# A change to a kernel

A Trainium2 kernel in raw Bass. Each change is traced through the code before it is run; then its result is given, and at the end why.

## The inputs

From the reference program:

~~~python
D_MODEL = 1024
BATCH = 1
SEQ = 256
DEPTH = 2
N_MEM = 256
XA_HEADS = 4
XA_HD = D_MODEL // XA_HEADS
W_A = D_MODEL
H_A = 8
HD_A = W_A // H_A
CONV_A = 4
C_RG = 8.0
W_B = D_MODEL // 2
POOL_WINDOWS = (2, 4, 8, 16)
G_B = len(POOL_WINDOWS)
HD_B = W_B // G_B
IN_AB = 2 * W_A + W_B
OUT_AB = W_A + W_B
CONV_C = 31
D_FF = 3 * D_MODEL
CONV_F = 3
EPS = 1e-6
N_EVEN = (DEPTH + 1) // 2
N_ODD = DEPTH // 2
DEPTH_2 = 1
HEAD_DIM = 64
BLOCK = 128
DIL_PATTERNS = ((128, 1), (512, 4), (2048, 16))
N_DIL_GROUPS = 3
DIL_HEADS_PER_GROUP = 8
DIL_HEADS = N_DIL_GROUPS * DIL_HEADS_PER_GROUP
DIL_WIDTH = DIL_HEADS * HEAD_DIM
DIL_MERGED = DIL_HEADS_PER_GROUP * HEAD_DIM
SWA_WINDOW = 128
SWA_Q_HEADS = 16
SWA_KV_HEADS = 2
SWA_Q_WIDTH = SWA_Q_HEADS * HEAD_DIM
SWA_KV_WIDTH = SWA_KV_HEADS * HEAD_DIM
IN_WIDTHS = (DIL_WIDTH, DIL_WIDTH, DIL_WIDTH, SWA_Q_WIDTH, SWA_KV_WIDTH, SWA_KV_WIDTH, D_MODEL, D_MODEL)
IN_WIDTH = sum(IN_WIDTHS)
MOE_GROUPS = 4
EXPERTS_PER_GROUP = 8
def setup_inputs(seed=0):
    out = dict(first_inputs(seed))
    for name, value in second_inputs(seed + 1).items():
        if name != "x":
            out[name + "_2"] = value
    return out
def setup_inputs(seed=0):
    import zlib
    import numpy as np
    out = dict(_drawn_inputs(seed))
    spreads = {}
    factors = {'a_gate_x_b': 8.0,
     'a_gate_a_b': 8.0,
     'c_norm': 8.501,
     'c_b_pw1': 14.597,
     'c_ln_b': 7.907,
     'c_b_pw2': 2.7,
     'xa_norm': 8.0,
     'xa_mem_norm': 6.512,
     'f_dw_b': 8.106,
     'b_group_2': 8.0,
     'b_router_2': 2.939,
     'c_dw_b': 8.0,
     'c_ln_g': 3.129}
    for name, (base, spread) in spreads.items():
        noise = np.random.default_rng([zlib.crc32(name.encode()), seed]).standard_normal(out[name].shape)
        drawn = base * np.exp(spread * noise) if base else spread * noise
        out[name] = __import__('jax').numpy.asarray(drawn.astype(out[name].dtype))
    for name, factor in factors.items():
        out[name] = (out[name] * factor).astype(out[name].dtype)
    return out
~~~

## The kernel

This version passes the check below. Parts that the changes do not touch are left out, as marked.

~~~python
from contextlib import ExitStack, contextmanager
import numpy as np
import concourse.bass as bass
from concourse import mybir
F32 = mybir.dt.float32
F32R = mybir.dt.float32r
ACT = mybir.ActivationFunctionType
ALU = mybir.AluOpType
AX = mybir.AxisListType
P = 128
T = 256
TT = T // P
D = 1024
KC = D // P
SLAB = 1024
EPS = 1e-6
NEG = -1e30
FF = 3 * D
FJ = FF // P
NE = 32
DE = 512
CAP = 64
PAIRS_E = NE // 2
EXPERT = 12
CONV_A, CONV_C, CONV_F = 4, 31, 3
# ... lines 26 to 35 left out
SPLIT = 4
AHEAD = 3
LEADS = ("xa0", "f0", "c", "xa1", "f1", "mix")
LEAD = 3
# ... lines 40 to 60 left out
USES, USE0 = [], {}
def _uses(name, who):
    USE0[name] = len(USES)
    USES.extend(who)
# ... lines 65 to 68 left out
def x_count(order, l, kind=None, h=0, qt=0):
    total = sum(X_PARTS[k] for k, _ in order)
    at = order.index((kind, h)) if kind else 0
# ... lines 72 to 79 left out
def heads_of(m):
    kind, i = HEADS2[m]
# ... lines 82 to 84 left out
FILLS = [[("win", n) for n in range(46 + 3 * m, 49 + 3 * m)] for m in range(4)]
FILLS += [[("win", n) for n in range(58, 62)], [("brd", 0), ("brd", 1)], [("brd", 2), ("brd", 3)]]
FILLS += [[("brs", 0), ("brs", 1)]] + [[("brs", n)] for n in range(2, 6)] + [[("brs", 6), ("brs", 7)]]
_uses("abin", "v" * 20)
_uses("gk", "aavvv" * 4)
# ... lines 90 to 102 stand in the diff
    return sum(1 for w in USES[:u + 1] if w == who)
NORMS = {n: i for i, n in enumerate(
    ["ab", "mem", "xa0", "f0", "c", "ln", "xa1", "f1", "mix", "final", "moe", "out"])}
def sq_no(name):
    return NORMS[name] - (NORMS[name] > NORMS["mix"])
# ... lines 108 to 125 left out
def k0_slab(j):
    return S0["gk"] + 3 * (j // 2) + 1 + j % 2
# ... lines 128 to 152 left out
def ffn0(name):
    return FJ * int(name[-1])
class At:
    def __init__(self, base, step=0, i=None):
        self.base, self.step, self.i = base, step, i
    def __add__(self, k):
        return At(self.base + k, self.step, self.i)
    def of(self, f):
        a = f(self.base)
        if self.i is None:
            return a
        return self.i * (f(self.base + self.step) - a) + a
class Program:
    def __init__(self, eng, chain):
        self.eng, self.chain, self.count, self.last, self.before = eng, chain, {}, None, []
    def done(self, ins, sem=None):
        sem = self.chain if sem is None else sem
        if self.last is not None:
            self.before = self.before[-1:] + [(self.last, self.count[self.last.name])]
        ins.then_inc(sem, 1)
        base, k = self.count.get(sem.name, (None, 0))
        self.count[sem.name] = (base, k + 1)
        self.last = sem
    def fence(self, back=0):
        if self.last is not None:
            sem, (base, k) = self.before[-back] if back else (self.last, self.count[self.last.name])
            self.eng.wait_ge(sem, k if base is None else base + k)
# ... lines 180 to 182 left out
        before = {s.name: self.count.get(s.name, (None, 0))[1] for s in raised}
# ... lines 184 to 192 left out
        self.last = last
def program(nc, stream, experts, cols_in, konst_in, masks_in, x_in, mem_in, router_in, out):
    ctx = ExitStack()
    with ctx:
        first_free = (nc.sbuf_base + 63) // 64 * 64
        def sb(name, where, at_kb, shape, dt=F32):
            return nc.alloc_sbuf_tensor_at(name, shape, dt, offset=first_free + OFF[where] + int(at_kb * KB))
        sems = {}
        def S(name):
            if name not in sems:
                sems[name] = ctx.enter_context(nc.semaphore(name))
            return sems[name]
        raw = sb("raw", "raw", 0, [P, RAW, SLAB])
# ... lines 206 to 216 stand in the diff
        mem1 = sb("mem_t1", "arena", 34, [P, KC, T])
        cols = sb("cols", "cols", 0, [P, NCOL])
        ident = sb("ident", "konst", 0, [P, P])
        inv = sb("inv_count", "konst", 0.5, [P, 4, T])
        masks = sb("masks", "konst", 0.5, [P, 4, 3 * P])
        q_t = sb("q_t", "arena", 0, [P, KC, T])
# ... lines 223 to 225 left out
        z = sb("z", "arena", 24, [P, 20, T])
        xr = sb("xr", "arena", 0, [P, KC, T])
        a_t = sb("a_t", "al", 0, [P, KC, T])
        pt = sb("pt", "arena", 24, [P, 2, TT, T])
        prob = sb("prob", "arena", 28, [P, 2, TT, T])
        hpad = sb("hpad", "arena", 24, [P, KC, T + CONV_C])
# ... lines 232 to 240 stand in the diff
        v2 = sb("v2", "arena", 33, [P, TT, 1664])
        gt = sb("gt", "mh", 0, [P, 16, T])
        sc = sb("sc", "raw", 24, [P, 2, 2, 3, 3 * P])
        pt2 = sb("pt2", "raw", 42, [P, 4, 3 * P])
        htok_hi = sb("h_by_token_hi", "mh", 0, [P, TT, D], F32R)
        htok_lo = sb("h_by_token_lo", "ml", 0, [P, TT, D], F32R)
        silu = sb("silu", "arena", 8, [P, DE])
# ... lines 248 to 255 left out
        xg = [sb(f"gathered{n}", "arena", (12, 33)[n], [P, KC, 4, CAP]) for n in range(2)]
# ... lines 257 to 292 left out
        most = sb("most", "konst", 3.375, [P, 1])
# ... lines 294 to 301 left out
        rstd_b = sb("rstd_b", "tmp", 5.5, [P, T])
# ... lines 303 to 313 left out
        pw = [ctx.enter_context(nc.psum_tensor(f"pw{n}", [P, 512], F32)) for n in range(4)]
# ... lines 315 to 319 left out
        def col(name, n=0, step=0, i=None):
            if i is None:
                return cols[:, C0[name] + n:C0[name] + n + 1]
            return cols[:, bass.ds(i * step + (C0[name] + n), 1)]
        raw_in = [S(f"raw_in{n}") for n in range(RAW)]
        moe_in = [S(f"moe_in{n}") for n in range(RING)]
        once_in = {n: S(f"once_in{n}") for n in ONCE}
# ... lines 327 to 332 stand in the diff
        parts_ready, col_full = S("mean_parts_ready"), S("mean_column_full")
        rstd_b_ready = S("rstd_spread")
        pair_hi, pair_lo = S("a_hi"), S("a_lo")
# ... lines 336 to 341 left out
        def wait_split(eng, s):
            if split_no(s.base) % 2 == 0:
                eng.wait_ge(w_lo_v, s.of(lambda n: split_no(n) // 2 + 1))
            else:
                eng.wait_ge(w_lo_p, s.of(lambda n: (split_no(n) + 1) // 2))
        def wait_raw(eng, s):
            eng.wait_ge(raw_in[slot_of(s.base)], s.of(lambda n: 16 * fills_of(n)))
        def wait_expert(eng, s):
            m = (s.base - S0["moe"]) // 2
            if m in ONCE:
                eng.wait_ge(once_in[m], 16)
            else:
                eng.wait_ge(moe_in[place_no(m)], 16 * (round_no(m) + 1))
# ... lines 355 to 361 stand in the diff
                eng.wait_ge(acc_full, (KC - 1) * ACCS[phase] + n + 1)
            else:
                wait_slab(eng, At(S0[phase] + dict(PHASES)[phase] - 1))
        def wait_new_x(eng, phase, c):
            eng.wait_ge(acc_out, KC * ACCS[phase] + c + 1)
# ... lines 367 to 407 left out
        def _(sp):
            def load(s, d=None):
# ... lines 410 to 418 left out
                src = stream[d.base] if d.i is None else \
                    stream[bass.ds(d.i * d.step + d.base, 1), :, :].rearrange("a p n -> (a p) n")
                sp.dma_start(raw[:, slot_of(b), :], src).then_inc(raw_in[slot_of(b)], 16)
# ... lines 422 to 425 left out
            def shift_out(lo, hi, dst, landed):
                n = T + CONV_C - TURNS + 1
                sp.wait_ge(S("glu_out"), hi)
                for turn in range(TURNS):
                    for b in range(P // 32):
                        sp.dma_start(dst[32 * turn:32 * turn + 32, :, b, :],
                                     hpad[32 * b:32 * b + 32, lo:hi, turn:turn + n]).then_inc(landed, 16)
# ... lines 433 to 436 left out
            for s in range((early + 6) * RAW, late * RAW):
# ... lines 438 to 441 left out
                if s == S0["k1"] + RAW + 1:
                    wait_slab(sp, At(S0["pw1"] + 15))
# ... lines 444 to 449 left out
            wait_emptied(sp, USE0["win"] + 16)
# ... lines 451 to 462 left out
            for s in range(SHORT1 - 2 * RAW, S0["moe"]):
# ... lines 464 to 471 left out
                if s == S0["brs"] + 2:
                    wait_slab(sp, At(S0["win"] + 61))
# ... lines 474 to 505 left out
        def _(act):
            A = Program(act, S("scalar_chain"))
            def split(s):
# ... lines 509 to 511 left out
                if S0["v1"] <= s.base < S0["v1"] + SPLIT:
                    wait_slab(act, s + -(SPLIT + CW))
                elif S0["q0"] <= s.base < S0["q0"] + SPLIT:
                    wait_slab(act, s + -(SPLIT + 12))
                elif s.base >= S0["gk"] + SPLIT:
                    wait_slab(act, s + -SPLIT)
# ... lines 518 to 544 left out
            def mem_hi(l, c):
                act.wait_ge(S("mem_normed"), KC * l + c + 1)
                src = mem1 if l else mem
# ... lines 548 to 551 left out
            for n in range(20):
# ... lines 553 to 556 left out
                if n + 1 in TAP_AT:
                    h = TAP_AT.index(n + 1)
                    wait_emptied(act, USE0["abin"] + 4 + h)
                    A.done(act.activation(xr[:, h, :], z[:, 8 + h, :], ACT.Identity, bias=col("a_conv_b", h),
                                          scale=col("a_conv_w", h * CONV_A + CONV_A - 1)), S("xr_first"))
# ... lines 562 to 568 left out
            for n in range(4):
# ... lines 570 to 573 left out
                for h in (2 * n, 2 * n + 1):
# ... lines 575 to 580 left out
                    A.done(act.activation(t[2 + h % 2][:], pw[u % 4][:, T:2 * T], ACT.Tanh, bias=hba[:, h:h + 1],
                                          scale=0.5), empty_a)
# ... lines 583 to 791 left out
            for j in range(4):
                act.wait_ge(S("h_turned"), j + 1)
                A.done(act.activation(htok_hi[:, j // 2, 512 * (j % 2):512 * (j % 2) + 512], pw[j][:, :], ACT.Copy,
                                      scale=rcol[:, j // 2:j // 2 + 1]), S("h_turned_hi"))
# ... lines 796 to 810 left out
            def y_hi(p, i, h):
# ... lines 812 to 816 left out
                bank = pw[2 + h] if p + 1 < PAIRS_E else pw[h]
# ... lines 818 to 825 left out
            def period(p, i):
# ... lines 827 to 836 left out
                wait_slab(act, At(gu_slab(p) + 15, 96 if i is not None else 0, i))
                if p:
                    act.wait_ge(S("hidden_done"), pp.of(lambda n: n))
# ... lines 840 to 866 left out
        def _(pool):
            G = Program(pool, S("pool_chain"))
            def split(s):
                if s.base >= S0["moe"] or unsplit(s.base) or split_no(s.base) % 2 == 0:
                    return
                pool.wait_ge(w_hi, s.of(lambda n: split_no(n) + 1))
# ... lines 873 to 886 left out
            for n in range(20):
# ... lines 888 to 891 left out
                if n in (7, 10, 13, 16):
                    g = (n - 7) // 3
                    wait_emptied(pool, USE0["abin"] + g)
                    src = z[:, 16 + g, :]
                    for j in range(g + 1):
                        d, dst = 1 << j, t[2 + j % 2][:]
# ... lines 898 to 900 left out
                        src = dst
# ... lines 902 to 919 left out
            def glu(name, J):
                base = S0[name]
                def step(j, i=None):
                    st = 12 if i is not None else 0
                    g = At(glu_slab(base, J, "g", j), st, i)
                    jj = At(j, 4 if i is not None else 0, i)
# ... lines 926 to 932 left out
                    pool.wait_ge(S("ffn_hid_hi"), (jj + 1).of(lambda n: n + ffn0(name)))
# ... lines 934 to 968 left out
        def _(dve):
            V = Program(dve, S("vector_chain"))
            def split(s):
                if s.base >= S0["moe"] or unsplit(s.base) or split_no(s.base) % 2 == 1:
                    return
                dve.wait_ge(w_hi, s.of(lambda n: split_no(n) + 1))
# ... lines 975 to 1001 left out
            def pair_lo_parts(pair, gain):
                for c in range(KC):
                    dve.wait_ge(pair_hi, KC * PAIRS[pair] + c + 1)
                    V.done(dve.scalar_tensor_tensor(al[:, c, :], x[:, c, :], gain_of(gain, c),
                                                    ah[:, c, :].bitcast(F32), ALU.mult, ALU.subtract), pair_lo)
            def take_sums(phase, bias=None, sums=acc_of):
                for c in range(KC):
# ... lines 1009 to 1014 left out
                    if bias is None:
                        ins = dve.tensor_tensor(x[:, c, :], sums(c), x[:, c, :], ALU.add)
                    else:
# ... lines 1018 to 1030 stand in the diff
                V.done(ins, empty_v)
            dve.memset(ones[:], 1.0).then_inc(S("ones"), 1)
            V.done(dve.memset(mhalf, -0.5), S("constants"))
            dve.wait_ge(S("cols_in"), 16)
# ... lines 1035 to 1070 left out
            def mem_lo(l, c):
                dve.wait_ge(S("m_hi"), KC * l + c + 1)
                src = mem1 if l else mem
                V.done(dve.scalar_tensor_tensor(ml[:, c, :], src[:, c, :], col(f"mem_norm{l}", c),
                                                mh[:, c, :].bitcast(F32), ALU.mult, ALU.subtract), S("m_lo"))
            def xr_taps(h):
                dve.wait_ge(S("xr_first"), h + 1)
                for k in range(1, CONV_A):
                    V.fence()
                    V.done(dve.scalar_tensor_tensor(xr[:, h, k:T], z[:, 8 + h, 0:T - k],
                                                    col("a_conv_w", h * CONV_A + CONV_A - 1 - k), xr[:, h, k:T],
# ... lines 1082 to 1088 stand in the diff
                if n == 1:
                    norm_spread("ab", rstd_b[:])
                if n == 6:
                    norm_diag("mem")
                for k in ([0, 1] if n == 1 else [n] if n else []):
                    col_out("abin", k, z[:, 16 + k if k < 4 else 4 + k if k < 12 else k - 12, :], by=rstd_b[:])
# ... lines 1095 to 1111 left out
            def v0_out(half):
                wait_slab(dve, At(S0["v0"] + 4 * half + 3))
                for q in range(TT):
                    if half:
                        V.done(dve.tensor_copy(v_m[:, q, 512:1024], pw[(USE0["v0"] + q) % 4][:, :]), empty_v)
# ... lines 1117 to 1177 left out
            def x_low(l, h):
                dve.wait_ge(S("cross_scalar"), x_count(X_ACT, l, "high", h))
# ... lines 1180 to 1210 left out
            def glu(name, J):
                base, l = S0[name], name[-1]
                def step(j, i=None):
                    st, st4 = (12, 4) if i is not None else (0, 0)
                    g = At(glu_slab(base, J, "g", j), st, i)
                    jj = At(j, st4, i)
# ... lines 1217 to 1232 left out
                    if j >= 1:
                        up(j, jj, g + 1, u + 1)
                    if j == J - 1:
# ... lines 1236 to 1272 stand in the diff
                        step(j, i)
                for j in range(rest, J):
                    step(j)
# ... lines 1276 to 1354 left out
            for n in range(46):
# ... lines 1356 to 1375 left out
                for k in ([0, 1, 2] if n == 2 else [n] if n > 2 else []):
# ... lines 1377 to 1382 left out
                    elif k < 44:
                        if k % 4 == 3:
                            b = (k - 32) // 4
                            wait_slab(dve, At(S0["win"] + k))
# ... lines 1387 to 1392 left out
                    elif k == 45:
                        wait_slab(dve, At(S0["win"] + 45))
# ... lines 1395 to 1398 left out
            def branch_out(phase, first, chunks=range(KC)):
                for c in chunks:
                    wait_acc(dve, phase, c)
                    V.done(dve.scalar_tensor_tensor(gt[:, first + c, :], gt[:, first + c, :], 1.0, acc_of(c),
                                                    ALU.add, ALU.mult), acc_out)
            dve.wait_ge(S("masks_in"), 16)
# ... lines 1405 to 1410 stand in the diff
                    split(At(S0[phase] + n + AHEAD))
            def masked(m, g):
                kind = HEADS2[m][0]
                dve.wait_ge(S("a2_scores"), before(m) + g + 1)
                if 2 <= m < 6:
                    dve.wait_ge(S("a2_turned"), before(m - 1))
                elif m >= 8:
# ... lines 1418 to 1520 left out
            f1, sel2, f2, both_picks = halves(104, 120), halves(120, 136), halves(136, 152), halves(152, 168)
# ... lines 1522 to 1547 left out
            def step(ins, sem=None):
                V.done(ins, sem)
# ... lines 1550 to 1593 left out
            def make_onehot(g):
                if g.base >= 2:
                    dve.wait_ge(S("slots_turned"), g.of(lambda n: 2 * n - 2))
# ... lines 1597 to 1620 left out
            def y_lo(pp, h, bank=2):
                dve.wait_ge(S("expert_out_hi"), pp.of(lambda n: 2 * n + h + 1))
# ... lines 1623 to 1625 left out
            def period(p, i):
# ... lines 1627 to 1632 left out
                dve.wait_ge(S("slots_turned_out"), (pp + 1).of(lambda n: n))
# ... lines 1634 to 1637 left out
                dve.wait_ge(S("silu"), (pp + 1).of(lambda n: n))
                if p:
                    dve.wait_ge(S("hidden_turned"), pp.of(lambda n: n))
                dve.wait_ge(S("slot_gates"), (pp + 1).of(lambda n: 2 * n))
# ... lines 1642 to 1673 left out
            for c in range(KC):
                V.done(dve.scalar_tensor_tensor(x[:, c, :], x[:, c, :], col("g_final", c), acc[0][:, T:2 * T],
                                                ALU.mult, ALU.mult), S("x_final"))
        @block.tensor
        def _(pe):
            def tile3(dst, s, n, hi, lo, start, stop, **kw):
                w = slice(n * P, n * P + P)
# ... lines 1681 to 1686 stand in the diff
                for c in range(KC):
                    pe.wait_ge(sq_ready, KC * sq_no(name) + max(c, 2 * bank + 1) + 1)
                    rows = slice(32 * (c % 4), 32 * (c % 4) + 32)
                    last = pe.matmul(acc[bank][rows, 0:T], ones[:, 0:32] if weights is None else weights[:, c, :],
                                     src[:, c, :], start=(c < 4), stop=(c >= 4),
                                     skip_group_check=True)
                last.then_inc(stat_full, 1)
            def norm_column(name, bank=0):
                pe.wait_ge(parts_ready, NORMS[name] + 1)
                for q in range(TT):
                    last = pe.matmul(acc[bank][:, q:q + 1], parts_of(name)[:, q * P:q * P + P], ones[:, 0:1], start=True, stop=True)
                last.then_inc(col_full, 1)
            def norm_spread(name, bank=0):
                pe.wait_ge(diag_ready, TT * spread_no(name))
                for q in range(TT):
# ... lines 1702 to 1733 stand in the diff
                    return w[:, (s0 + n) % SPLIT, k * P:k * P + P]
                def lows(n):
                    for k in range(KC):
                        if n == 0:
                            pe.wait_ge(pair_lo, KC * PAIRS[pair] + k + 1)
# ... lines 1739 to 1741 left out
                for n in range(LEAD):
                    wait_emptied(pe, u0 + n - 4)
                    wait_split(pe, At(s0 + n))
                    for k in range(KC):
                        if n == 0:
                            pe.wait_ge(pair_hi, KC * PAIRS[pair] + k + 1)
# ... lines 1748 to 1763 left out
            def spread_at(name):
                return lambda k: norm_spread(name) if k == 5 else None
            def row_slab(s, k, first, last, sums=acc_of, free=None):
                wait_split(pe, s)
                for n in range(KC):
                    if free:
                        free(n)
                    ins = tile3(sums(n), s, n, yh[:, k, :], yl[:, k, :], first and n % 2 == 0, last,
                                skip_group_check=True)
                    if last and n < KC - 1:
                        ins.then_inc(acc_full, 1)
                ins.then_inc(slab_done, 1)
# ... lines 1776 to 1783 left out
            def value_slab(s, kk, banks, hi, lo, between=None):
                wait_split(pe, s)
                slot = s.base % SPLIT
                for e in range(2):
                    k, w = 2 * kk + e, slice(e * 512, e * 512 + 512)
                    for q in range(TT):
                        dst, tk = banks[q][:, :], slice(q * P, q * P + P)
# ... lines 1791 to 1796 left out
            def values(s0, u0, hi, lo, half, hook=None, between=None):
                for q in range(TT):
                    wait_emptied(pe, u0 + 2 * half + q - 4)
# ... lines 1800 to 1809 left out
            def conv():
                pe.wait_ge(acc_out, KC * ACCS["pw2"])
                pe.wait_ge(rstd_b_ready, NORMS["c"] + 1)
                for c in range(KC):
# ... lines 1814 to 1819 left out
                    for j in range(STEPS):
                        for b in range(P // 32):
                            w = (j * 4 + b) * 32
                            ins = pe.matmul(conv_acc(c)[32 * b:32 * b + 32, 0:T], raw[:, slot_of(s.base), w:w + 32],
                                            shifted(c)[:, b, TURNS * j:TURNS * j + T], start=(j == 0),
                                            stop=(j == STEPS - 1), skip_group_check=True)
                    ins.then_inc(slab_done, 1)
# ... lines 1827 to 1839 left out
            def x_score(l, h):
                wait_emptied(pe, USE0[f"q{l}"] + 2 * h + 1)
# ... lines 1842 to 1858 left out
            def x_mix(l, h):
                u = USE0[f"x{l}"] + x_bank("mix", h)
                wait_emptied(pe, u - 4)
                wait_emptied(pe, USE0[f"x{l}"] + x_bank("turn", h) + 1)
# ... lines 1863 to 1878 left out
            def queries_hook(l):
                def hook(k):
                    if k + LEAD in (4, 6):
                        x_score(l, (k + LEAD) // 2 - 2)
                return hook
            def h_cols(h, dc):
# ... lines 1885 to 1896 stand in the diff
                def step(j, i=None):
                    st, st4 = (12, 4) if i is not None else (0, 0)
                    g, jj = At(glu_slab(base, J, "g", j), st, i), At(j, st4, i)
                    if j == 0:
# ... lines 1901 to 1910 stand in the diff
                            pe.wait_ge(rstd_b_ready, NORMS[name] + 1)
                        row(j - 2, jj + -2, g + 2)
                trips, rest = glu_steps(J)
# ... lines 1914 to 1949 left out
            for n in range(4):
# ... lines 1951 to 1958 left out
                    last.then_inc(S("gate_products"), 1)
                wait_emptied(pe, u + 2 - 4)
                pe.wait_ge(S("pooled"), n + 1)
# ... lines 1962 to 1968 stand in the diff
                if half:
                    for q in range(TT):
                        wait_emptied(pe, USE0["v0"] + q - 4)
                banks = [pw[(USE0["v0"] + q) % 4] if half else acc[2 + q] for q in range(TT)]
# ... lines 1973 to 1975 left out
            for n in range(12):
                s = At(S0["about"] + n)
                wait_raw(pe, s)
                if n < 4:
                    wait_emptied(pe, USE0["gk"] + 5 * n + 2)
                else:
                    pe.wait_ge(S("ya_ready"), n - 3)
                for c in range(KC):
                    last = tile1(acc_of(c), s, c, z[:, 16 + n, :] if n < 4 else xr[:, n - 4, :],
                                 n == 0 and c % 2 == 0, n == 11, skip_group_check=True)
                    if n == 11 and c < KC - 1:
                        last.then_inc(acc_full, 1)
# ... lines 1988 to 2002 stand in the diff
            row_phase("pw2", range(8), lambda k: pe.wait_ge(S("ln_lo"), k + 1), "ln")
            cross_layer(1)
            lead("win", "mix", "win")
# ... lines 2006 to 2017 stand in the diff
                wait_emptied(pe, u + q - 4)
                dst, slot, tk = pw[(u + q) % 4][:, 0:P], s.base % SPLIT, slice(q * P, q * P + P)
                for k in range(KC):
                    w = slice(k * P, k * P + P)
                    pe.matmul(dst, ah[:, k, tk], wh[:, slot, w], start=(k == 0), stop=False)
# ... lines 2023 to 2025 left out
            def fill(m, k, inside=None):
                for phase, n in FILLS[m][k:k + 1]:
                    if phase == "win":
                        s = At(S0["win"] + n)
                        wait_split(pe, s)
# ... lines 2031 to 2037 stand in the diff
            def branch_slab(phase, n, inside=None):
                if n == 0 and phase == "brd":
                    pe.wait_ge(acc_out, KC * ACCS[phase])
# ... lines 2041 to 2049 left out
            def scores(m, g):
                kind = HEADS2[m][0]
# ... lines 2052 to 2057 left out
                for qt in range(TT):
                    for e in range(2):
                        qc, kc, half = heads_at(kind, heads_of(m)[e], g)
                        last = pe.matmul(score_bank(m, g, e)[:, keys_of(qt)], q2[half:half + 64, qc, qt * P:qt * P + P],
                                         k2[half:half + 64, kc, 0:P * (qt + 1)], start=True, stop=True,
                                         skip_group_check=True)
                last.then_inc(S("a2_scores"), 1)
            def turn2(m, g):
# ... lines 2066 to 2069 left out
                else:
                    pe.wait_ge(S("attn2_lo"), m)
                    pe.wait_ge(S("gate_out"), 16)
# ... lines 2073 to 2077 left out
            def mix2(m, g):
                kind, G_ = HEADS2[m][0], groups(m)
# ... lines 2080 to 2089 left out
            drain(USE0["win"] + 41)
# ... lines 2091 to 2162 left out
            pe.matmul(acc[2][:, 0:TT * NE], until, chosen[:].rearrange("p q e -> p (q e)"), start=True, stop=False,
                      skip_group_check=True)
            pe.matmul(acc[2][:, NE:TT * NE], ones[:], chosen[:, 0, :], start=False, stop=True,
                      skip_group_check=True).then_inc(S("places"), 1)
            for q in range(TT):
                last = pe.matmul(acc[1][:, 0:NE], ones[:], chosen[:, q, :], start=(q == 0), stop=(q == 1),
                                 skip_group_check=True)
# ... lines 2170 to 2172 left out
            def gather_part(j, part, first, last):
                for n in range(2):
                    c = 2 * (j % 4) + n
                    for q in range(TT):
                        ins = pe.matmul(gather_bank(j)[:, n * T:n * T + T], part[:, q, c * P:c * P + P],
# ... lines 2178 to 2183 left out
            def both(s, stationary, bank, first, last):
                wait_expert(pe, s)
                for h in range(2):
                    for e in range(2):
                        rows = slice(CAP * e, CAP * e + CAP)
                        ins = pe.matmul(pw[bank + h][rows, :], stationary(e),
                                        expert_pair(s.base - S0["moe"])[:, e, 512 * h:512 * h + 512], start=first, stop=last,
                                        skip_group_check=True)
                        if h == 1:
                            ins.then_inc(slab_done, 1)
            def turn(p, bank=2):
                pe.wait_ge(S("hidden_done"), (p + 1).of(lambda n: n))
# ... lines 2196 to 2213 left out
            def scatter(p, i, chunks=range(KC)):
                pp = per_trip(p, i)
                ending = p == PAIRS_E - 1
                if not ending:
                    pe.wait_ge(S("expert_out_lo"), pp.of(lambda n: 2 * n + 2))
                pe.wait_ge(S("slots_turned_out"), (pp + 1).of(lambda n: n))
                for c in chunks:
                    if ending and c % 4 == 0:
                        pe.wait_ge(S("expert_out_lo"), 2 * p + 1 + c // 4)
                    for part in (ye_hi, ye_lo):
                        last = pe.matmul(acc_of(c), part[:, c * P:c * P + P], back[:, p % 2, :],
                                         start=False, stop=(p == PAIRS_E - 1 and part is ye_lo),
                                         skip_group_check=True)
# ... lines 2227 to 2230 left out
            def down_last(s0):
                for n in range(4):
                    wait_expert(pe, At(s0 + 2 * n))
                    for kk in range(2):
                        k = 2 * (n % 2) + kk
                        for e in range(2):
                            ins = pe.matmul(pw[n // 2][CAP * e:CAP * e + CAP, :], ht_last[:, k, CAP * e:CAP * e + CAP],
# ... lines 2238 to 2383 left out
    pw1 = _col_slabs(a["c_w_pw1"][0])
    pw1 = np.stack([pw1[:8], pw1[8:]], 1).reshape(16, P, SLAB)
    w2 = a["w_in_2"][0]
    at = np.cumsum([0, 1536, 1536, 1536, 1024, 128, 128, 1024, 1024])
    qd, kd, vd, qs, ks, vs, gd, gs = (w2[:, at[n]:at[n + 1]] for n in range(8))
    qs = qs.reshape(D, 2, 8, 64).transpose(0, 2, 1, 3).reshape(D, D)
    win = [_col_slabs(qd), _col_slabs(kd), _col_slabs(qs), _value_slabs(vd), _col_slabs(ks), _col_slabs(vs),
           _col_slabs(gd), _col_slabs(gs)]
# ... lines 2392 to 2396 left out
    both = np.concatenate([a["w_e_gate_2"][0], a["w_e_up_2"][0]], 2).reshape(NE, KC, P, SLAB)
# ... lines 2398 to 2459 left out
~~~

## The check

Each version is built for the chip and then run in the instruction-level simulator with its race detector on. The run must end, and the outputs must be finite and agree with the reference within bounds. A version can fail by a data race, a semaphore race, a deadlock, NaN or inf, wrong values, a read of memory that it has not written, or a refusal by the build. The simulator fills memory that was never written with NaN and refuses most reads of bytes that still belong to an earlier tile. The race detector takes semaphore waits and drains, with what follows from them, as order. Queue order serves between TensorE's matmuls and transposes, except in the row-tile case below; on another engine it does not order a compute instruction's write after an earlier compute instruction's read, whatever the distance. It also counts as data races, when nothing orders them, two engines on one PSUM bank and 32-partition quadrant, reads included; two matmuls from different row tiles of one tiling mode into one bank and quadrant; and two Pool instructions in which different Q7 cores both read or both write the same 16 partitions, the cores being counted from each operand's start partition. A wait on an engine's compute instruction covers its earlier compute instructions. Most reads of SBUF or PSUM bytes last written under another tensor's name are refused, padding included.

## Change 1, to the kernel above

~~~diff
--- before.py
+++ after.py
@@ -90,13 +90,13 @@
 _uses("v0", "vv")
 _uses("q0", "v" * 8)
 _uses("x0", "".join("aa" if k == "turn" else "v" for k, _ in X_PE if k != "score"))
-_uses("f0", "vv" * FJ)
+_uses("f0", "ch" * FJ)
 _uses("pw1", "v" * 16)
 _uses("k1", "v" * 8)
 _uses("v1", "v" * 4)
 _uses("q1", "v" * 8)
 _uses("x1", "".join("aa" if k == "turn" else "v" for k, _ in X_PE if k != "score"))
-_uses("f1", "vv" * FJ)
+_uses("f1", "ch" * FJ)
 _uses("win", "v" * (32 + 6 + 3))
 def emptied(u, who=None):
     who = who or USES[u]
@@ -206,11 +206,11 @@
         wh = sb("wh", "wh", 0, [P, SPLIT, SLAB], F32R)
         wl = sb("wl", "wl", 0, [P, SPLIT, SLAB], F32R)
         x = sb("x_res", "x", 0, [P, KC, T])
-        ah = sb("ah", "ah", 0, [P, KC, T], F32R)
-        al = sb("al", "al", 0, [P, KC, T], F32R)
+        a_pair = sb("a_pair", "ah", 0, [P, 2, KC, T], F32R)
+        ah, al = a_pair[:, 0, :, :], a_pair[:, 1, :, :]
         ax = sb("x_gained", "ah", 0, [P, KC, T])
-        mh = sb("mh", "mh", 0, [P, KC, T], F32R)
-        ml = sb("ml", "ml", 0, [P, KC, T], F32R)
+        m_pair = sb("m_pair", "mh", 0, [P, 2, KC, T], F32R)
+        mh, ml = m_pair[:, 0, :, :], m_pair[:, 1, :, :]
         yh = sb("yh", "yh", 0, [P, 12, T], F32R)
         yl = sb("yl", "yl", 0, [P, 12, T], F32R)
         mem = sb("mem_t", "arena", 16, [P, KC, T])
@@ -232,9 +232,7 @@
         shifted0 = sb("shifted0", "yh", 0, [P, EARLY_C, TURNS, T + CONV_C - TURNS + 1])
         shifted1 = sb("shifted1", "ah", 0, [P, KC - EARLY_C, TURNS, T + CONV_C - TURNS + 1])
         cv = sb("cv", "arena", 34, [P, KC, T])
-        gpad = sb("gpad", "arena", 24, [P, 2, T + 2])
         cf = sb("cf", "arena", 27, [P, 2, T])
-        uf = sb("uf", "arena", 29, [P, 2, T])
         hid = sb("hid", "arena", 31, [P, 2, T])
         q2 = sb("q2", "arena", 0, [P, 20, T])
         k2 = sb("k2", "arena", 20, [P, 13, T])
@@ -327,6 +325,7 @@
         w_hi, w_lo_v, w_lo_p = S("w_hi"), S("w_lo_vector"), S("w_lo_pool")
         slab_done, mm_done = S("slab_done"), S("products_done")
         empty_v, empty_a = S("bank_emptied_vector"), S("bank_emptied_scalar")
+        emptier = {"v": empty_v, "a": empty_a, "c": S("ffn_conv"), "h": S("ffn_hidden")}
         acc_full, acc_out = S("sum_full"), S("sum_taken")
         sq_ready, stat_full, ms_ready = S("squares"), S("sums_full"), S("mean_square")
         rstd_ready, diag_ready, bc_full = S("rstd_column"), S("diagonal"), S("spread_full")
@@ -355,7 +354,7 @@
         def wait_slab(eng, s):
             eng.wait_ge(slab_done, s.of(lambda n: n + 1))
         def wait_emptied(eng, u):
-            eng.wait_ge(empty_v if USES[u] == "v" else empty_a, emptied(u))
+            eng.wait_ge(emptier[USES[u]], emptied(u))
         def wait_acc(eng, phase, n):
             n |= 1
             if n < KC - 1:
@@ -1018,13 +1017,20 @@
                         ins = dve.scalar_tensor_tensor(x[:, c, :], acc_of(c), col(bias, c), x[:, c, :],
                                                        ALU.add, ALU.add)
                     V.done(ins, acc_out)
+            def low_added(bank, dst=None, sem=None):
+                V.done(dve.tensor_tensor(bank[:, 0:T] if dst is None else dst, bank[:, T:2 * T], bank[:, 0:T], ALU.add), sem)
+                if dst is None:
+                    V.fence()
             def col_out(name, n, dst, scale=None, by=None, slab=None):
                 u = USE0[name] + n
                 wait_slab(dve, At(S0[name] + (n if slab is None else slab)))
+                if by is None:
+                    low_added(pw[u % 4], dst, empty_v)
+                    return
+                if name in ("win", "pw1", "q0", "q1") and n >= LEAD:
+                    low_added(pw[u % 4])
                 b = pw[u % 4][:, 0:T]
-                if by is None:
-                    ins = dve.tensor_copy(dst, b)
-                elif scale is None:
+                if scale is None:
                     ins = dve.tensor_tensor(dst, b, by, ALU.mult)
                 else:
                     ins = dve.scalar_tensor_tensor(dst, b, scale, by, ALU.mult, ALU.mult)
@@ -1082,7 +1088,7 @@
                                                     ALU.mult, ALU.add), S("xr_ready") if k == CONV_A - 1 else None)
             def slab_out(s, u, dst):
                 wait_slab(dve, At(s))
-                V.done(dve.tensor_copy(dst, pw[u % 4][:, 0:T]), empty_v)
+                low_added(pw[u % 4], dst, empty_v)
             for n in range(20):
                 if n + AHEAD >= 20:
                     split(At(S0["abin"] + n + AHEAD))
@@ -1236,37 +1242,40 @@
                         dve.wait_ge(S("ffn_hid_lo"), j + 1 + ffn0(name))
                     if j != 1:
                         split(g + (2 + AHEAD))
-                def gate(j, jj, g, i):
-                    wait_slab(dve, g)
+                def gate(j, jj, s, i):
+                    wait_slab(dve, s)
                     V.fence()
-                    V.done(dve.tensor_tensor(gpad[:, j % 2, 2:T + 2], pw[(USE0[name] + 2 * j) % 4][:, 0:T],
-                                             rstd_b[:], ALU.mult), empty_v)
+                    bank = pw[(USE0[name] + 2 * j) % 4]
+                    g = bank[:, 0:T]
+                    if 2 * j >= LEAD:
+                        low_added(bank)
+                    V.done(dve.tensor_tensor(g, g, rstd_b[:], ALU.mult))
                     for k in range(CONV_F):
                         w = col(f"f_dw_w{l}", j * CONV_F + CONV_F - 1 - k, 4 * CONV_F, i)
                         V.fence()
                         if k == 0:
-                            V.done(dve.tensor_scalar(cf[:, j % 2, :], gpad[:, j % 2, 2:T + 2], w,
-                                                     col(f"f_dw_b{l}", j, 4, i), ALU.mult, ALU.add))
+                            V.done(dve.tensor_scalar(cf[:, j % 2, :], g, w, col(f"f_dw_b{l}", j, 4, i),
+                                                     ALU.mult, ALU.add))
                         else:
-                            V.done(dve.scalar_tensor_tensor(cf[:, j % 2, :], gpad[:, j % 2, 2 - k:T + 2 - k], w,
-                                                            cf[:, j % 2, :], ALU.mult, ALU.add),
+                            V.done(dve.scalar_tensor_tensor(cf[:, j % 2, k:T], g[:, 0:T - k], w, cf[:, j % 2, k:T],
+                                                            ALU.mult, ALU.add),
                                    S("ffn_conv") if k == CONV_F - 1 else None)
                 def up(j, jj, s, u):
                     wait_slab(dve, s)
                     if j >= 2:
                         dve.wait_ge(S("ffn_hid_lo"), (jj + -1).of(lambda n: n + ffn0(name)))
                     V.fence()
-                    V.done(dve.tensor_tensor(uf[:, j % 2, :], pw[u % 4][:, 0:T], rstd_b[:], ALU.mult), empty_v)
+                    if 2 * j + 1 >= LEAD:
+                        low_added(pw[u % 4])
+                    up_b = pw[u % 4][:, 0:T]
+                    V.done(dve.tensor_tensor(up_b, up_b, rstd_b[:], ALU.mult))
                     V.fence()
                     dve.wait_ge(S("ffn_act"), (jj + 1).of(lambda n: n + ffn0(name)))
-                    V.done(dve.tensor_tensor(hid[:, j % 2, :], cf[:, j % 2, :], uf[:, j % 2, :], ALU.mult),
-                           S("ffn_hidden"))
-                V.fence()
-                V.done(dve.memset(gpad[:, :, 0:2], 0.0))
+                    V.done(dve.tensor_tensor(hid[:, j % 2, :], up_b, cf[:, j % 2, :], ALU.mult), S("ffn_hidden"))
                 trips, rest = glu_steps(J)
                 for j in range(4):
                     step(j)
-                raised = {w_lo_v: 6, S("ffn_hidden"): 4, empty_v: 8, S("ffn_conv"): 4, S("vector_chain"): 8}
+                raised = {w_lo_v: 6, S("ffn_hidden"): 4, S("ffn_conv"): 4, S("vector_chain"): 24}
                 last = w_lo_v if glu_slab(base, J, "u", 7) % 2 == 0 else S("ffn_hidden")
                 with V.loop(trips, raised, last) as i:
                     for j in range(4, 8):
@@ -1405,6 +1414,7 @@
             def gate_out(m, k):
                 for phase, n in FILLS[m][k:k + 1]:
                     wait_slab(dve, At(S0["win"] + n))
+                    low_added(pw[3])
                     V.done(dve.tensor_tensor(gt[:, n - 46, :], pw[3][:, 0:T], rstd_b[:], ALU.mult), S("gate_out"))
             def ahead2(m, k):
                 for phase, n in FILLS[m][k:k + 1]:
@@ -1681,6 +1691,12 @@
                 pe.matmul(dst, wh[:, s.base % SPLIT, w], hi, start=start, stop=False, **kw)
                 pe.matmul(dst, wl[:, s.base % SPLIT, w], hi, start=False, stop=False, **kw)
                 return pe.matmul(dst, wh[:, s.base % SPLIT, w], lo, start=False, stop=stop, **kw)
+            def tile2(bank, s, n, pair, start, stop):
+                w = slice(n * P, n * P + P)
+                pe.matmul(bank[:, 0:2 * T], wh[:, s.base % SPLIT, w], pair, start=start, stop=False,
+                          skip_group_check=True)
+                return pe.matmul(bank[:, 0:T], wl[:, s.base % SPLIT, w], pair[:, 0, :], start=False, stop=stop,
+                                 skip_group_check=True)
             def tile1(dst, s, n, src, start, stop, **kw):
                 return pe.matmul(dst, raw[:, slot_of(s.base), n * P:n * P + P], src, start=start, stop=stop, **kw)
             def sq_sums(name, bank=0, weights=None, src=sq):
@@ -1702,32 +1718,32 @@
                     last = pe.matmul(acc[bank][:, T + q * P:T + q * P + P], ones[:], diag[:, q, :], start=True, stop=True)
                 last.then_inc(bc_full, 1)
             def drain(u):
-                for who, sem in (("v", empty_v), ("a", empty_a)):
+                for who, sem in emptier.items():
                     if u and emptied(u - 1, who):
                         pe.wait_ge(sem, emptied(u - 1, who))
-            def col_slab(s, u, hi, lo, wait_n=None, first_ready=None):
+            def col_slab(s, u, pair, wait_n=None, first_ready=None):
                 wait_split(pe, s)
                 if wait_n is not None:
                     pe.wait_ge(empty_v, wait_n)
                 for k in range(KC):
                     if first_ready is not None:
                         first_ready(k)
-                    last = tile3(pw[u % 4][:, 0:T], s, k, hi[:, k, :], lo[:, k, :], k == 0, k == KC - 1)
+                    last = tile2(pw[u % 4], s, k, pair[:, :, k, :], k == 0, k == KC - 1)
                 last.then_inc(slab_done, 1)
-            def col_phase(name, n, hi, lo, ready=None, hook=None, straight=None, s_off=0, u_off=0):
+            def col_phase(name, n, pair, ready=None, hook=None, straight=None, s_off=0, u_off=0):
                 s0, u0 = S0[name] + s_off, USE0[name] + u_off
                 straight = straight or (8 if n == 8 else 4)
                 v0 = emptied(u0 - 1, "v") if u0 else 0
                 for k in range(straight):
                     if u0 + k >= 4:
                         wait_emptied(pe, u0 + k - 4)
-                    col_slab(At(s0 + k), u0 + k, hi, lo, None, ready if k == 0 else None)
+                    col_slab(At(s0 + k), u0 + k, pair, None, ready if k == 0 else None)
                     if hook:
                         hook(k)
                 if n > straight:
                     with pe.Fori(0, (n - straight) // 4) as i:
                         for j in range(straight, straight + 4):
-                            col_slab(At(s0 + j, 4, i), u0 + j, hi, lo, i * 4 + (v0 + j - 3))
+                            col_slab(At(s0 + j, 4, i), u0 + j, pair, i * 4 + (v0 + j - 3))
             def lead(phase, name, pair):
                 s0, u0 = S0[phase], USE0[phase]
                 def w_at(w, n, k):
@@ -1885,12 +1901,11 @@
                 return slice(h * 256 + dc * P, h * 256 + dc * P + P)
             def glu(name, J):
                 base, u0 = S0[name], USE0[name]
-                v0 = emptied(u0 - 1, "v")
                 drain(u0)
                 def bank_free(j, jj, kind):
                     if j < 2:
                         return
-                    pe.wait_ge(empty_v, (jj + -2).of(lambda n: v0 + 2 * n + (1 if kind == "g" else 2)))
+                    pe.wait_ge(S("ffn_conv" if kind == "g" else "ffn_hidden"), (jj + -1).of(lambda n: n + ffn0(name)))
                 def row(j, jj, s, last=False):
                     pe.wait_ge(S("ffn_hid_lo"), (jj + 1).of(lambda n: n + ffn0(name)))
                     row_slab(s, j % 4, j == 0, last)
@@ -1901,10 +1916,10 @@
                         lead(name, name, name)
                     if j >= 2:
                         bank_free(j, jj, "g")
-                        col_slab(g, u0 + 2 * j, ah, al)
+                        col_slab(g, u0 + 2 * j, a_pair)
                         bank_free(j, jj, "u")
                     if j >= 1:
-                        col_slab(g + 1, u0 + 2 * j + 1, ah, al, None, spread_at(name) if j == 1 else None)
+                        col_slab(g + 1, u0 + 2 * j + 1, a_pair, None, spread_at(name) if j == 1 else None)
                     if j >= 2:
                         if j == 2:
                             pe.wait_ge(acc_out, KC * ACCS[name])
@@ -1962,7 +1977,7 @@
                 tile1(pw[(u + 2) % 4][:, 0:T], s, 4, z[:, 16 + n, :], True, True).then_inc(slab_done, 1)
                 for j in (2 * n, 2 * n + 1):
                     wait_emptied(pe, u + 3 + j % 2 - 4)
-                    col_slab(At(k0_slab(j)), u + 3 + j % 2, mh, ml, None,
+                    col_slab(At(k0_slab(j)), u + 3 + j % 2, m_pair, None,
                              None if j else lambda k: pe.wait_ge(S("m_lo"), k + 1))
             pe.wait_ge(rstd_b_ready, NORMS["mem"] + 1)
             for half in range(2):
@@ -1988,15 +2003,15 @@
                 last.then_inc(slab_done, 1)
             def cross_layer(l):
                 lead(f"q{l}", f"xa{l}", f"q{l}")
-                col_phase(f"q{l}", 8 - LEAD, ah, al, spread_at(f"xa{l}"), queries_hook(l), 8 - LEAD, LEAD, LEAD)
+                col_phase(f"q{l}", 8 - LEAD, a_pair, spread_at(f"xa{l}"), queries_hook(l), 8 - LEAD, LEAD, LEAD)
                 cross(l)
                 row_phase(f"wo{l}", range(8),
                           lambda k: wait_emptied(pe, USE0[f"x{l}"] + x_bank("mix", k // 2)), f"xa{l}")
                 glu(f"f{l}", FJ)
             cross_layer(0)
             lead("pw1", "c", "pw1")
-            col_phase("pw1", 16 - LEAD, ah, al, spread_at("c"), None, 5, LEAD, LEAD)
-            col_phase("k1", 8, mh, ml, lambda k: pe.wait_ge(S("m_lo"), KC + k + 1))
+            col_phase("pw1", 16 - LEAD, a_pair, spread_at("c"), None, 5, LEAD, LEAD)
+            col_phase("k1", 8, m_pair, lambda k: pe.wait_ge(S("m_lo"), KC + k + 1))
             conv()
             values(S0["v1"], USE0["v1"], mh, ml, 0, ln_hook, ln_column)
             values(S0["v1"], USE0["v1"], mh, ml, 1)
@@ -2006,12 +2021,12 @@
             def final_spread(k):
                 if k + LEAD == 6:
                     norm_spread("final")
-            col_phase("win", 32 - LEAD, ah, al, spread_at("mix"), final_spread, 5, LEAD, LEAD)
+            col_phase("win", 32 - LEAD, a_pair, spread_at("mix"), final_spread, 5, LEAD, LEAD)
             for b in range(3):
                 values(S0["win"] + 32 + 4 * b, USE0["win"] + 32 + 2 * b, ah, al, 0)
             s, u = At(S0["win"] + 44), USE0["win"] + 38
             wait_emptied(pe, u - 4)
-            col_slab(s, u, ah, al)
+            col_slab(s, u, a_pair)
             s, u = s + 1, u + 1
             wait_split(pe, s)
             for q in range(TT):
@@ -2031,7 +2046,7 @@
                         if n >= 47:
                             pe.wait_ge(S("gate_out"), n - 46)
                         for k in range(KC):
-                            last = tile3(pw[3][:, 0:T], s, k, ah[:, k, :], al[:, k, :], k == 0, k == KC - 1)
+                            last = tile2(pw[3], s, k, a_pair[:, :, k, :], k == 0, k == KC - 1)
                         last.then_inc(slab_done, 1)
                     else:
                         branch_slab(phase, n, inside)
~~~

### Trace

1. Hunks in order.
 - `USES`: `f0`, `f1` go from `"vv"` to `"ch"`.
 - Allocation: `a_pair` [P,2,KC,T] at "ah" and `m_pair` at "mh" replace `ah/al/mh/ml`. `gpad` and `uf` are gone.
 - `emptier` maps v, a, c, h to semaphores; `wait_emptied` uses it.
 - `low_added` is new on Vector; `col_out` and `slab_out` use it.
 - `gate` and `up` work in place in PSUM banks `pw[...]`. Loop counts `raised` change: `empty_v` dropped, `vector_chain` 8→24.
 - `gate_out` gains `low_added(pw[3])`.
 - Tensor: `tile2` writes `bank[:, 0:512]`. `drain`, `col_slab`, `col_phase`, `bank_free` and their callers follow.

2. Pair layout. `ah` covers KC*T*4 = 8 KiB per partition, so `al` is now at "ah" + 8 KiB. `OFF` is left out. `a_t` still sits at "al", and its neighbours are unaffected if "al" is 8 KiB after "ah". `gt` at "mh" is [P,16,T] = 16 KiB in the old code, and `htok_lo` is at "ml". Writes and matmul reads of hi and lo now share the name `a_pair`, so no cross-name read appears. The space total cannot be formed, but no new area is reserved if those offsets are adjacent.

3. `tile2` arithmetic. First matmul: stationary `wh`, moving `pair[:, :, k, :]` = 2×256 = 512 columns, output `bank[:, 0:512]` = 2048 bytes, exactly one bank. The partition step stays in dim 0, and the stride between hi and lo is an element step. Columns 0:T get wh·hi, columns T:2T get wh·lo. The second adds wl·hi to 0:T. At k=0 `start=True` is only on the first, which clears the bank and sets all 512 columns' bits; the second then accumulates. At k=7 everything is accumulated, and TensorE order carries the completion signal on `last`. The product wanted is the sum of both halves.

4. Who adds the halves, and where are they unwritten? `lead` keeps its three-product form as far as printed, for n = 0, 1, 2. With `by` given, `col_out` adds only for `n >= LEAD`; `gate` adds when `2*j >= 3`, so j ≥ 2; `up` adds when `2*j+1 >= 3`, so j ≥ 1. `lead` covers uses 0 (g0), 1 (u0), 2 (g1), so the conditions match. `abin` is absent from the name tuple and all its printed calls use `by=`. `k1` with `by=None` comes from `col_phase(... m_pair)` and has both halves. `slab_out`'s callers are left out; the printed k0 slabs use `col_slab`.

5. FFN bank release. At j=2 gate, the bank is (u0+4)%4, that of j=0. `bank_free` waits `ffn_conv` ≥ j-1 = 1 plus `ffn0`; `ffn_conv` is raised at k=2 of gate 0, the last reader of `g`. For "u", `ffn_hidden` ≥ 1, raised by the `hid` multiply, the last reader of `up_b`. For j=23 both are 22. For `f1`, `ffn0` = 24 and the counts carry on from 24. `emptied` for the next phase counts c and h in `USES`, 24 each, which agrees. This closes.

6. Loop counts. Per middle step j: gate adds chain increments for `low_added`, scaling, k=0, k=1, giving 4; k=2 raises `ffn_conv`. `up` adds `low_added` and scaling, giving 2; `hid` raises `ffn_hidden`. Six times four steps is 24, as declared; `ffn_conv` and `ffn_hidden` are 4 each. `empty_v` is no longer raised. This closes.

7. Ordering on Vector. `low_added` without `dst` ends in `V.fence()`, so the following in-place multiply waits on it. In `gate`, each of k=0, 1, 2 is preceded by a fence, which covers the scaling write. In `up`, `V.fence()` precedes the `hid` multiply. The removed `gpad` zero border is replaced by `cf[:, j % 2, k:T]` with `g[:, 0:T - k]`: column t gets g[t-k] only for t ≥ k, the same causal convolution. Bank conflicts: for one j, Vector's banks are released to TensorE only by the waits in step 5. No race appears in printed lines.

8. Operand legality of the new instructions, one by one.
 - `tensor_tensor(g, g, rstd_b)`: one PSUM input, fp32 output to PSUM. Legal.
 - `scalar_tensor_tensor(cf, g, w, cf)`: one PSUM tensor. Legal.
 - `tensor_tensor(hid, up_b, cf)`: one PSUM tensor. Legal.
 - `low_added`: `tensor_tensor(dst, bank[:, T:2 * T], bank[:, 0:T], ALU.add)`. Both tensor inputs are in PSUM, in the same bank.

 The Trainium skill's PSUM page says a VectorE instruction may take at most one tensor input from PSUM; given two, trn2 reads the second as zeros and reports no error. Neither operand is a pointer scalar, and the instruction is not one of the excepted match pairs.

9. Following `low_added` with the second input zero: for k0, `slab_out` writes wh·lo + 0. The main part wh·hi + wl·hi, held in `bank[:, 0:T]`, is lost, so keys become a tiny residual. The same happens at every q, pw1 and win column from n = 3, at gates from j = 2, at `up` from j = 1 and in every `gate_out`. Values stay finite: no NaN enters, since columns T:2T were written by `tile2`. The outcome is attention scores near zero and, from j = 1, FFN hidden units near zero, far beyond split-rounding error.

10. Could the build stop it first? The skill describes the case as running without error, where it names refusals for other PSUM faults. So wrong values are better supported than a refusal, although a builder assertion is possible. A simulator that does not model the single PSUM input would let the add give the right sum.

11. Remaining: `drain` loops over four semaphores and waits only where the count is non-zero, so early calls have no false waits. `gate_out` uses `pw[3]` serially: TensorE waits `gate_out` ≥ n-46 before each fill from 47, and `low_added` precedes the instruction that raises it. Its multiply reads after the inner fence. These close.

12. Weighing: synchronization, bank release and counts close. The fault that is certain on every schedule is `low_added` reading two PSUM tensors, first met at the first k0 slab taken out through it. Forecast: finite but wrong values, with refusal by the build as the next candidate.

Verdict before the run: it gives wrong values (chance of passing: 22 in 100).

### Result

The version was refused by the build.

~~~text
AssertionError: tensor_tensor: in0 and in1 cannot both be in PSUM; an instruction reads at most one non-scalar input from PSUM (copy one to SBUF first)
  line 967, in program: @block.vector
  line 1142, in _: slab_out(k0_slab(2 * n), u + 3, k_t[:, 2 * n, :])
  line 1091, in slab_out: low_added(pw[u % 4], dst, empty_v)
  line 1021, in low_added: V.done(dve.tensor_tensor(bank[:, 0:T] if dst is None else dst, bank[:, T:2 * T], bank[:, 0:T], ALU.add), sem)
~~~

## Trying a fix

Step 8 found it: `low_added` takes `bank[:, T:2 * T]` and `bank[:, 0:T]`, the message's `in0` and `in1`, both from PSUM. Version line 1021 is refused first through `slab_out` at line 1142; all callers share the slip. With one half copied to SBUF first, as the message puts it, each needs room there for that half.

~~~diff
--- before.py
+++ after.py
@@ -1018,6 +1018,8 @@
                                                        ALU.add, ALU.add)
                     V.done(ins, acc_out)
-            def low_added(bank, dst=None, sem=None):
-                V.done(dve.tensor_tensor(bank[:, 0:T] if dst is None else dst, bank[:, T:2 * T], bank[:, 0:T], ALU.add), sem)
+            def low_added(bank, room, dst=None, sem=None):
+                V.done(dve.tensor_copy(room, bank[:, T:2 * T]))
+                V.fence()
+                V.done(dve.tensor_tensor(bank[:, 0:T] if dst is None else dst, room, bank[:, 0:T], ALU.add), sem)
                 if dst is None:
                     V.fence()
@@ -1026,8 +1028,8 @@
                 wait_slab(dve, At(S0[name] + (n if slab is None else slab)))
                 if by is None:
-                    low_added(pw[u % 4], dst, empty_v)
+                    low_added(pw[u % 4], dst, dst, empty_v)
                     return
                 if name in ("win", "pw1", "q0", "q1") and n >= LEAD:
-                    low_added(pw[u % 4])
+                    low_added(pw[u % 4], dst)
                 b = pw[u % 4][:, 0:T]
                 if scale is None:
@@ -1089,5 +1091,5 @@
             def slab_out(s, u, dst):
                 wait_slab(dve, At(s))
-                low_added(pw[u % 4], dst, empty_v)
+                low_added(pw[u % 4], dst, dst, empty_v)
             for n in range(20):
                 if n + AHEAD >= 20:
@@ -1249,5 +1251,5 @@
                     g = bank[:, 0:T]
                     if 2 * j >= LEAD:
-                        low_added(bank)
+                        low_added(bank, cf[:, j % 2, :])
                     V.done(dve.tensor_tensor(g, g, rstd_b[:], ALU.mult))
                     for k in range(CONV_F):
@@ -1267,5 +1269,5 @@
                     V.fence()
                     if 2 * j + 1 >= LEAD:
-                        low_added(pw[u % 4])
+                        low_added(pw[u % 4], hid[:, j % 2, :])
                     up_b = pw[u % 4][:, 0:T]
                     V.done(dve.tensor_tensor(up_b, up_b, rstd_b[:], ALU.mult))
@@ -1276,5 +1278,5 @@
                 for j in range(4):
                     step(j)
-                raised = {w_lo_v: 6, S("ffn_hidden"): 4, S("ffn_conv"): 4, S("vector_chain"): 24}
+                raised = {w_lo_v: 6, S("ffn_hidden"): 4, S("ffn_conv"): 4, S("vector_chain"): 32}
                 last = w_lo_v if glu_slab(base, J, "u", 7) % 2 == 0 else S("ffn_hidden")
                 with V.loop(trips, raised, last) as i:
@@ -1415,5 +1417,5 @@
                 for phase, n in FILLS[m][k:k + 1]:
                     wait_slab(dve, At(S0["win"] + n))
-                    low_added(pw[3])
+                    low_added(pw[3], gt[:, n - 46, :])
                     V.done(dve.tensor_tensor(gt[:, n - 46, :], pw[3][:, 0:T], rstd_b[:], ALU.mult), S("gate_out"))
             def ahead2(m, k):
~~~

Each addition now reads one half from SBUF, in a place that its caller overwrites later anyway, so no space is added. Fences separate copy, addition and later overwrite. Two more chain increments per FFN step raise 24 to 32. The risks are a left-out `col_out` caller whose `dst` is also `by`, and a fault in the unbuilt Tensor block, such as `tile2` shapes or upper bank halves in use. Passing is somewhat likelier than not. Chance of passing: 62 in 100.

The patched version passed the check.

The run confirms that the copy into SBUF, the fences and `vector_chain` at 32 pass the check together, though not on a chip, and no hunk was tested alone. The fault is cured for the check, with `tile2` kept; the price is one more copy and fence per two-half bank. Using `dst` as room in `col_out` and `slab_out` was a guess about callers that are mostly left out; the pass shows only that they allow it under the check.

## Why change 1 failed

The rule that decides is the PSUM page's in the Trainium skill: a VectorE instruction may take at most one tensor input from PSUM. The builder enforces it for `tensor_tensor`. Before the change, `tile3` accumulated all three products in columns 0 to T, so `tensor_copy`, or the multiply by `rstd_b`, took one PSUM operand. With `tile2`, the low product has columns of its own, and adding the halves with `tensor_tensor`, as `low_added` does, takes a second operand.

On a chip. The build refuses this version, so no program exists and nothing reaches a chip.

The trace in hindsight. Step 8 found the cause and quoted the right instruction. Step 10 chose the wrong outcome: "The skill describes the case as running without error", so "wrong values are better supported than a refusal". The page's sentence that the second input reads as zeros, with no error reported, describes the chips, not the builder. The check lists a refusal by the build as a failure, and both operands are visibly slices of `bank`, a PSUM tensor, when the instruction is built, so a refusal precedes any value. Step 9's numerical consequences therefore never arose, and step 12's forecast of finite but wrong values, with the verdict, fails with step 10's choice.

Step 4 says that `slab_out`'s callers are left out; step 9 takes the k0 slabs to go through `slab_out`, and step 12 names the first of them as the first fault. The traceback confirms both. Step 8 also says "Legal" of the single-PSUM instructions; the patched version keeps them. Step 6's count of 24 was right for the failing version: 4 in `gate` and 2 in `up`, times four.

To carry over. When a change adds a VectorE instruction, count its tensor inputs from PSUM, whether they lie in one bank or in two, and leave out pointer scalars. If there are two, and the instruction is not one of the excepted match pairs, it breaks the rule; for `tensor_tensor` the build refuses it before any wrong value can arise.
